# A change to a kernel

A Trainium2 kernel in Tile for eight cores. Each change is traced through the code before it is run; then its result is given, and at the end why.

## The inputs

From the reference program:

~~~python
D_MODEL = 1024
BATCH = 1
SEQ = 256
DEPTH = 2
N_MIXERS = 2
ALPHA = (2 * DEPTH) ** 0.25
BETA = (8 * DEPTH) ** -0.25
LN_EPS = 1e-5
D_FF = 2816
GM_WIDTH = 3 * D_MODEL
GM_CHUNK = 128
GM_GROUPS = 16
GM_GCH = GM_WIDTH // GM_GROUPS
HEAD_DIM = 64
N_HEADS = D_MODEL // HEAD_DIM
N_KV = 4
HPG = N_HEADS // N_KV
CMP_BLOCK = 32
CMP_STRIDE = 16
CMP_HIDDEN = 256
SLC_BLOCK = 64
SLC_TOP = 16
WINDOW = 512
Q_BLOCK = 128
ROPE_THETA = 10000.0
NEG = -1e30
NSA_COLS = N_HEADS * HEAD_DIM + 6 * N_KV * HEAD_DIM + 3 * N_HEADS
kernel_name = 'hybrid_gmlp_nsa_macaron_deepnorm'
_first_inputs = setup_float32
_narrow_inputs = setup_float32
_drawn_inputs = setup_float32
def setup_float32(seed: int = 0) -> dict:
    key = jax.random.key(0)
    kx, k0, k1 = jax.random.split(key, 3)
    out = {'x': jax.random.normal(kx, (BATCH, SEQ, D_MODEL), jnp.float32)}
    out.update(_layer(k0, 'l0_', 0))
    out.update(_layer(k1, 'l1_', 1))
    return out
def setup_float32(seed=0):
    import zlib
    import numpy as np
    out = dict(_first_inputs(seed))
    spreads = {}
    factors = {'l0_ln1_g': 5.372,
     'l0_ln1_b': 5.1,
     'l0_gm_ln_g': 8.0,
     'l0_gm_ln_b': 8.0,
     'l0_ln2_g': 5.856,
     'l0_ln2_b': 5.371,
     'l0_ln3_g': 5.567,
     'l0_ln3_b': 5.403,
     'l1_ln1_g': 5.599,
     'l1_ln1_b': 5.219,
     'l1_nsa_cmp_pe_k': 8.0,
     'l1_nsa_cmp_w1_k': 2.751,
     'l1_nsa_cmp_pe_v': 19.074,
     'l1_ln2_g': 28.674,
     'l1_ln2_b': 27.176,
     'l1_ln3_g': 31.964,
     'l1_ln3_b': 30.361}
    for name, (base, spread) in spreads.items():
        noise = np.random.default_rng([zlib.crc32(name.encode()), seed]).standard_normal(out[name].shape)
        drawn = base * np.exp(spread * noise) if base else spread * noise
        out[name] = __import__('jax').numpy.asarray(drawn.astype(out[name].dtype))
    for name, factor in factors.items():
        out[name] = (out[name] * factor).astype(out[name].dtype)
    return out
def setup_float32(seed=0):
    out = dict(_narrow_inputs(seed))
    wider = {'l1_ln2_g': 4.68, 'l1_ln2_b': 4.68, 'l1_ln3_g': 6.34, 'l1_ln3_b': 6.35}
    for name, times in wider.items():
        mean = out[name].mean()
        out[name] = (mean + times * (out[name] - mean)).astype(out[name].dtype)
    return out
def setup_float32(seed=0):
    import zlib
    import numpy as np
    out = dict(_drawn_inputs(seed))
    spreads = {}
    factors = {}
    for name, (base, spread) in spreads.items():
        noise = np.random.default_rng([zlib.crc32(name.encode()), seed]).standard_normal(out[name].shape)
        drawn = base * np.exp(spread * noise) if base else spread * noise
        out[name] = __import__('jax').numpy.asarray(drawn.astype(out[name].dtype))
    for name, factor in factors.items():
        out[name] = (out[name] * factor).astype(out[name].dtype)
    return out
def setup_inputs():
    return {k: jnp.asarray(v).astype(jnp.bfloat16) for k, v in setup_float32(0).items()}
~~~

## The kernel

This version passes the check below.

~~~python
import math
import ml_dtypes
import numpy as np
import concourse.bass as bass
from concourse import mybir
BF = mybir.dt.bfloat16
FH = mybir.dt.float16
F32 = mybir.dt.float32
ACT = mybir.ActivationFunctionType
ALU = mybir.AluOpType
AX = mybir.AxisListType
ENG = mybir.EngineType
GROUPS = [list(range(8))]
ALPHA = 4.0 ** 0.25
EPS = 1e-5
NSUB = 6
CORES = ("core_a", "core_b", "hbm")
def input_shard_spec():
    spec = {}
    for l in (0, 1):
        for f in (1, 2):
            spec[f"l{l}_ffn{f}_w_out"] = (CORES, None)
    spec["l0_gm_ln_g"] = (CORES,)
    spec["l0_gm_ln_b"] = (CORES,)
    spec["l0_gm_w_s"] = (CORES, None, None)
    spec["l0_gm_b_s"] = (CORES, None)
    spec["l0_gm_w_out"] = (CORES, None)
    spec["l1_nsa_w_out"] = (CORES, None)
    return spec
def _consts():
    p = np.arange(128)
    eye = np.eye(128, dtype=np.float32)
    causal = np.where(p[None, :] <= p[:, None], 0.0, -1e30).astype(np.float32)
    n = np.arange(16)
    cm = []
    for x in (0, 1):
        t = 128 * x + p
        ok = (16 * n + 31)[None, :] <= t[:, None]
        ok &= (n < 15)[None, :]
        cm.append(np.tile(np.where(ok, 0.0, -1e30).astype(np.float32), (1, 2)))
    tril = (p[None, :] <= p[:, None]).astype(np.float32)
    cb = np.concatenate([causal, causal, cm[0], cm[1], tril], axis=1)
    ce = np.concatenate([eye, 0.5 * eye], axis=1)
    bm = ((p[:, None] // 8) == (p[None, :] // 8)).astype(np.float32) / 8.0
    cs = np.concatenate([bm, np.zeros((128, 1)), np.full((128, 1), EPS), np.full((128, 1), -0.5)], axis=1)
    freq = (10000.0 ** (-np.arange(32, dtype=np.float32) / np.float32(32))).astype(np.float32)
    cols = []
    for x in (0, 1):
        ang = (128 * x + p).astype(np.float32)[:, None] * freq[None, :]
        c, s = np.cos(ang), np.sin(ang)
        c64 = np.concatenate([c, c], axis=1)
        s64 = np.concatenate([-s, s], axis=1)
        cols.append(np.concatenate([0.125 * c64, 0.125 * c64, c64, c64], axis=1))
        cols.append(np.concatenate([0.125 * s64, 0.125 * s64, s64, s64], axis=1))
    angc = (16 * n + 31).astype(np.float32)[None, :] * freq[p % 32][:, None]
    cols += [np.cos(angc), np.sin(angc)]
    cols.append((p >= 31).astype(np.float32)[:, None])
    cf = np.concatenate(cols, axis=1).astype(np.float32)
    return ce.astype(ml_dtypes.bfloat16), cb.astype(ml_dtypes.bfloat16), cs.astype(np.float32), cf
NEED = {0: 0, 1: 7, 2: 13, 3: 19, 4: 33, 5: 39}
PACE = {("R", 0, 0): 2, ("R", 0, 1): 2, ("G", 0, 0): 3, ("G", 0, 1): 1}
for _i in (2, 3, 4, 5):
    for _X in (0, 1):
        PACE["R", _i, _X] = 3
FFN_AT = {-1: 1, 2: 1, 3: 1, 7: 1}
AT = {1: {-1: 1, 2: 1, 4: 1, 5: 1}, 2: FFN_AT, 3: FFN_AT, 4: {-1: 1, 0: 1, 1: 1, 2: 1}, 5: FFN_AT}
class Kern:
    def __init__(self, tc, ins, outs):
        self.tc, self.nc, self.ins, self.out = tc, tc.nc, ins, outs[0]
    def mm(self, out, lhsT, rhs, start, stop):
        return self.nc.tensor.matmul(out, lhsT, rhs, start=start, stop=stop)
    def ps(self, shape, dt=F32, tag="mm"):
        return self.psum[tag].tile(shape, dt, name=tag, tag=tag)
    def wk(self, shape, dt, tag):
        pool = self.work1 if tag in ("ra", "rb", "hx", "hq", "pexp", "pb", "pT", "pc", "gsq", "gz", "gwr", "part0", "part1", "gv0", "gv1", "gu0", "gu1") else self.work
        return pool.tile(shape, dt, name=tag, tag=tag)
    def load(self, out, in_):
        d = self.nc.sync.dma_start(out=out, in_=in_)
        if self.gate is not None:
            info = mybir.DependencyInfo(mybir.DependencyClass.Sync, mybir.DependencyReason.DATA)
            self.tc.add_manual_dep(d.ins, self.gate.ins.name, info, reason="paced load")
    def release(self, n, gate):
        self.gate = gate
        for _ in range(min(n, len(self.loads))):
            self.loads.pop(0)()
        self.gate = None
    def ffn_chunks(self, l, f):
        ins, pid = self.ins, self.pid
        src = ins[f"l{l}_ffn{f}_w_in"].rearrange("(a p) f -> p a f", p=128)
        s2 = ins[f"l{l}_ffn{f}_w_out"]
        def win(a, q):
            def go():
                if (a, q) == (0, 0):
                    self.w[f"ffn{l}{f}"] = (self.fw.tile([128, 8, 2, 352], BF, name="wi", tag="wi"),
                                            self.fw.tile([128, 3, 1024], BF, name="wo", tag="wo"))
                wi = self.w[f"ffn{l}{f}"][0]
                self.load(wi[:, a:a + 4, q, :], src[:, a:a + 4, bass.ds(pid * 352 + 2816 * q, 352)])
            return go
        def wo2():
            wo = self.w[f"ffn{l}{f}"][1]
            self.load(wo[:, 0:2, :], s2[0:256, :].rearrange("(a p) f -> p a f", p=128))
            self.load(wo[0:96, 2, :], s2[256:352, :])
        return [win(0, 0), win(0, 1), win(4, 0), win(4, 1), wo2]
    def gm_chunks(self):
        ins, pp, pid = self.ins, self.pers, self.pid
        wv = pp.tile([128, 8, 384], BF, name="gwv")
        wu = pp.tile([128, 8, 384], BF, name="gwu")
        wgo = pp.tile([96, 4, 1024], BF, name="gwo")
        ws = pp.tile([128, 2, 128], BF, name="gws")
        gG = pp.tile([128, 384], BF, name="gG")
        gB = pp.tile([128, 384], BF, name="gB")
        bsr = pp.tile([128, 2, 128], BF, name="bsr")
        self.nc.gpsimd.memset(bsr[:], 0.0)
        src = ins["l0_gm_w_in"].rearrange("(a p) f -> p a f", p=128)
        self.w["gm"] = (wv, wu, wgo, ws, gG, gB, bsr)
        def small():
            self.load(self.cb[:], self.cbd[:, :])
            self.load(ws[:], ins["l0_gm_w_s"].rearrange("g t s -> t g s"))
            self.load(gG[:], ins["l0_gm_ln_g"][:].partition_broadcast(128))
            self.load(gB[:], ins["l0_gm_ln_b"][:].partition_broadcast(128))
            self.load(bsr[0:1, :, :], ins["l0_gm_b_s"][:, :].unsqueeze(0))
        def win(w, a, off):
            return lambda: self.load(w[:, a:a + 4, :], src[:, a:a + 4, bass.ds(pid * 384 + off, 384)])
        return [win(wv, 0, 3072), win(wv, 4, 3072), win(wu, 0, 0), win(wu, 4, 0), small,
                lambda: self.load(wgo[:], ins["l0_gm_w_out"].rearrange("(a p) f -> p a f", p=96))]
    def nsa_chunks(self):
        ins, pp, pid = self.ins, self.pers, self.pid
        wn = pp.tile([128, 8, 648], BF, name="wn")
        src = ins["l1_nsa_w_in"].rearrange("(a p) f -> p a f", p=128)
        grp = pid // 2
        w1 = pp.tile([128, 2, 16, 256], BF, name="w1")
        w2 = pp.tile([128, 2, 2, 64], BF, name="w2")
        pe = pp.tile([16, 2, 128], BF, name="pe")
        wno = pp.tile([128, 1024], BF, name="wno")
        self.w["nsa"] = (wn, w1, w2, pe, wno)
        def q():
            self.load(wn[:, :, 0:128], src[:, :, bass.ds(pid * 128, 128)])
            self.load(wn[:, :, 384:390], src[:, :, bass.ds(pid * 6 + 2560, 6)])
        def kv(j, c0):
            return lambda: self.load(wn[:, :, c0:c0 + 64], src[:, :, bass.ds(grp * 64 + 1024 + 256 * j, 64)])
        def small():
            for k, c in enumerate("kv"):
                self.load(pe[:, k, :], ins[f"l1_nsa_cmp_pe_{c}"].rearrange("(j l) d -> j (l d)", l=2))
                self.load(w2[:, k], ins[f"l1_nsa_cmp_w2_{c}"].rearrange("(b p) d -> p b d", p=128))
        def cw(k, h):
            s1 = ins[f"l1_nsa_cmp_w1_{'kv'[k]}"].rearrange("(j l) d h -> (l d) j h", l=2)
            return lambda: self.load(w1[:, k, h:h + 8, :], s1[:, h:h + 8, :])
        return [small] + [cw(k, h) for k in (0, 1) for h in (0, 8)] + [q] + \
            [kv(j, c0) for j, c0 in ((0, 392), (1, 520), (2, 128), (4, 192), (3, 256), (5, 320))] + \
            [lambda: self.load(self.cf[:], self.cfd[:, :]), lambda: self.load(wno[:], ins["l1_nsa_w_out"][:, :])]
    def lnp_chunk(self, i):
        def go():
            l, k = i // 3, i % 3 + 1
            for j, w in enumerate(("g", "b")):
                src = self.ins[f"l{l}_ln{k}_{w}"].rearrange("(g c) -> g c", c=128)
                src = src.unsqueeze(0).broadcast_to([16, 8, 128])
                self.load(self.lnp[:, 2 * i + j, :], src)
        return go
    def setup(self):
        nc, ins, pp = self.nc, self.ins, self.pers
        self.pid = nc.sync.partition_id()
        self.gate = None
        self.w = {}
        ce_np, cb_np, cs_np, cf_np = _consts()
        ced = nc.inline_tensor(ce_np, name="kce")
        csd = nc.inline_tensor(cs_np, name="kcs")
        self.cbd = nc.inline_tensor(cb_np, name="kcb")
        self.cfd = nc.inline_tensor(cf_np, name="kcf")
        ce = pp.tile([128, ce_np.shape[1]], BF, name="ce")
        cs = pp.tile([128, cs_np.shape[1]], F32, name="cs")
        self.cb = pp.tile([128, cb_np.shape[1]], BF, name="cb")
        self.cf = pp.tile([128, cf_np.shape[1]], F32, name="cf")
        self.lnp = pp.tile([128, 12, 128], BF, name="lnp")
        xt = pp.tile([128, 2, 1024], BF, name="xt")
        xres = pp.tile([128, 2, 128], BF, name="xres")
        x = ins["x"]
        nc.scalar.preload_act_table(ACT.Silu)
        nc.scalar.dma_start(out=ce[:], in_=ced[:, :])
        f01 = self.ffn_chunks(0, 1)
        nc.sync.dma_start(out=xt[:, 0, :], in_=x[0, 0:128, :])
        f01[0]()
        f01[1]()
        nc.sync.dma_start(out=xt[:, 1, :], in_=x[0, 128:256, :])
        f01[2]()
        f01[3]()
        f01[4]()
        for X in (0, 1):
            nc.scalar.dma_start(
                out=xres[:, X, :],
                in_=x[0][bass.ds(nc.scalar.partition_id() * 16 + 128 * X, 16), :].rearrange("t (g c) -> (t g) c", c=128))
        nc.scalar.dma_start(out=cs[:], in_=csd[:, :])
        self.lnp_chunk(0)()
        self.loads = self.gm_chunks()
        self.loads.insert(5, self.lnp_chunk(1))
        f02 = self.ffn_chunks(0, 2)
        self.loads += f02 + [self.lnp_chunk(2)] + self.ffn_chunks(1, 1) + [self.lnp_chunk(3)] + self.nsa_chunks() + \
            [self.lnp_chunk(4)] + self.ffn_chunks(1, 2) + [self.lnp_chunk(5)]
        self.nload = len(self.loads)
        self.ident = ce[:, 0:128]
        self.halfI = ce[:, 128:256]
        self.identh = pp.tile([128, 128], FH, name="identh")
        self.causal2 = self.cb[:, 0:256].rearrange("p (h s) -> p h s", h=2)
        self.cmask = [self.cb[:, 256 + 32 * X:288 + 32 * X].rearrange("p (h n) -> p h n", h=2) for X in (0, 1)]
        self.tril = self.cb[:, 320:448]
        self.bm = cs[:, 0:128]
        self.epsc = cs[:, 128:130]
        self.mhalf = cs[:, 130:131]
        self.cos = [self.cf[:, 512 * X:256 + 512 * X] for X in (0, 1)]
        self.sin = [self.cf[:, 256 + 512 * X:512 + 512 * X] for X in (0, 1)]
        self.cosc = self.cf[:, 1024:1040]
        self.sinc = self.cf[:, 1040:1056]
        self.anym = self.cf[:, 1056:1057]
        warm = pp.tile([128, 512], BF, name="warm")
        nc.vector.memset(warm[:], 0.0)
        self.warm = warm
        self.heat(10)
        nc.vector.tensor_copy(self.identh[:], self.ident)
        self.xt, self.xres = xt, xres
        self.x0T = pp.tile([128, 2, 8, 128], BF, name="x0T")
        self.res = [None, None]
    def heat(self, n):
        wp = self.ps([128, 512])
        for _ in range(n):
            self.mm(wp[:], self.warm[:, 0:128], self.warm[:], True, True)
    def xT0(self, X):
        nc = self.nc
        tp = self.ps([128, 8, 128], BF, "s")
        for g in range(8):
            nc.tensor.transpose(tp[:, g, :], self.xt[:, X, g * 128:(g + 1) * 128], self.ident)
        nc.vector.tensor_copy(self.x0T[:, X, 0:4, :], tp[:, 0:4, :])
        nc.scalar.copy(self.x0T[:, X, 4:8, :], tp[:, 4:8, :])
    def split_residual(self, xf, X):
        nc = self.nc
        hi = self.wk([128, 128], BF, f"rhi{X}")
        lo = self.wk([128, 128], BF, f"rlo{X}")
        nc.scalar.mul(hi[:], xf, ALPHA)
        nc.vector.scalar_tensor_tensor(lo[:], xf, ALPHA, hi[:], ALU.mult, ALU.subtract)
        self.res[X] = (hi, lo)
    def xs(self, i, X, g):
        if i == 0:
            return self.x0T[:, X, g, :]
        if i in (1, 4):
            return self.ag[i - 1][X][:].rearrange("p r (t g) -> p (r t) g", g=8)[:, :, g]
        return self.ag[i - 1][X][:, :, g * 16:(g + 1) * 16]
    def bcast(self, dst, src, **kw):
        sem = self.sems[self.nsem]
        self.nsem += 1
        n = self.cc.remote_dma_broadcast_einops(dst, src, remote_sem=sem, **kw)
        self.cc.wait_inc(sem, n, acquire=[dst])
    def rsdt(self, i):
        return FH if i < 5 else BF
    def rsv(self, i, X):
        ap = self.rs[i][X][:]
        return ap if i < 5 else ap.bitcast(BF)
    def out_proj(self, i, X, terms):
        nc = self.nc
        part = self.wk([128, 1024], self.rsdt(i), f"part{X}")
        o = [self.ps([128, 256]) for _ in range(4)]
        nt = len(terms)
        first = nt - 1 if nt == 3 else nt // 2
        order = [(n, k) for n in (0, 1) for k in range(first)] + [(n, k) for n in (0, 1) for k in range(first, nt)] +             [(n, k) for n in (2, 3) for k in range(nt)]
        for q, (n, k) in enumerate(order):
            l, r = terms[k]
            self.mm(o[n][:], l, r[:, n * 256:(n + 1) * 256], k == 0, k == nt - 1)
            if k == nt - 1:
                c = n * 256
                if n % 2:
                    g = nc.scalar.copy(part[:, c:c + 256], o[n][:])
                else:
                    nc.vector.tensor_copy(part[:, c:c + 256], o[n][:])
            if q % 2 and q < len(order) - 1:
                yield
        self.bcast(self.rsv(i, X), part[:], rearrange="R (S t) (g c) -> S (t g) R c", sizes={"t": 16, "g": 8})
        self.release(PACE.get(("R", i, X), 2), g)
    def hmul(self, h, hT, b):
        nc = self.nc
        m = (128, 128, 96)[b]
        sg = self.wk([128, 128], F32, "sg")
        nc.scalar.activation(sg[0:m], h[0][0:m], ACT.Silu)
        nc.vector.tensor_mul(hT[0:m, b, :], sg[0:m], h[1][0:m])
    def ffn(self, i, X, l, f):
        wi, wo = self.w[f"ffn{l}{f}"]
        hT = self.wk([128, 3, 128], BF, f"hT{X}")
        for b in range(3):
            m = (128, 128, 96)[b]
            h = [self.ps([128, 128]), self.ps([128, 128])]
            for q in range(2):
                for g in range(8):
                    self.mm(h[q][0:m, :], wi[:, g, q, b * 128:b * 128 + m], self.xs(i, X, g), g == 0, g == 7)
                if q == 0:
                    yield
            self.hmul(h, hT, b)
            yield
        terms = [(hT[0:m, b, :], wo[0:m, b, :]) for b, m in enumerate((128, 128, 96))]
        yield from self.out_proj(i, X, terms)
    def ffn0_in(self, X, a):
        wi, _ = self.w["ffn01"]
        if a == 0:
            self.h0 = getattr(self, "h0", {})
            self.h0[X] = [self.ps([128, 2, 128], F32, t) for t in (("mm", "mm", "mm"), ("mm", "mm", "y"))[X]]
        for q in range(2):
            for b in range(3):
                m = (128, 128, 96)[b]
                for g in range(a, a + 4):
                    self.mm(self.h0[X][b][0:m, q, :], wi[:, g, q, b * 128:b * 128 + m], self.xs(0, X, g),
                            g == 0 and q == 0, g == 7 and q == 1)
    def ffn0_out(self, X):
        _, wo = self.w["ffn01"]
        hT = self.wk([128, 3, 128], BF, f"hT{X}")
        for b in range(3):
            self.hmul([self.h0[X][b][:, q, :] for q in (0, 1)], hT, b)
        yield from self.out_proj(0, X, [(hT[0:m, b, :], wo[0:m, b, :]) for b, m in enumerate((128, 128, 96))])
    def gm_pre(self):
        nc = self.nc
        wv, wu, wgo, ws, gG, gB, bsr = self.w["gm"]
        wm = self.pers.tile([128, 2, 128], BF, name="gwm")
        self.gwT = self.pers.tile([128, 2, 128], BF, name="gwT")
        for g in range(2):
            nc.vector.tensor_mul(wm[:, g, :], ws[:, g, :], self.tril)
        tp = self.ps([128, 2, 128], BF, "s")
        for g in range(2):
            nc.tensor.transpose(tp[:, g, :], wm[:, g, :], self.ident)
        nc.vector.tensor_copy(self.gwT[:], tp[:])
        self.one0 = self.pers.tile([128, 96], BF, name="one0")
        nc.gpsimd.memset(self.one0[:], 0.0)
        nc.gpsimd.memset(self.one0[0:1, :], 1.0)
    def gm(self, i, X):
        nc = self.nc
        wv, wu, wgo, ws, gG, gB, bsr = self.w["gm"]
        vp = self.ps([128, 384])
        for g in range(8):
            self.mm(vp[:], self.xs(i, X, g), wv[:, g, :], g == 0, g == 7)
            if g == 3:
                yield
        v = self.wk([128, 384], F32, f"gv{X}")
        st = self.wk([128, 2], F32, f"gst{X}")
        sq = self.wk([128, 384], F32, "gsq")
        nc.scalar.activation(v[:], vp[:], ACT.Gelu_apprx_tanh, accum_out=st[:, 0:1])
        gt = nc.vector.scalar_tensor_tensor(sq[:], v[:], 1.0, v[:], ALU.mult, ALU.mult, accum_out=st[:, 1:2])
        self.bcast(self.gst[X][:], st[:], repeat="R p f -> S p R f")
        self.release(PACE.get(("S", i, X), 1), gt)
        yield
        up = self.ps([96, 4, 128])
        for j in range(4):
            for g in range(8):
                self.mm(up[:, j, :], wu[:, g, j * 96:(j + 1) * 96], self.xs(i, X, g), g == 0, g == 7)
            if j == 2:
                s2 = self.wk([128, 2], F32, "gs2")
                nc.vector.tensor_reduce(s2[:], self.gst[X][:].rearrange("p r k -> p k r"), AX.X, ALU.add)
                mu = self.wk([128, 1], F32, "gmu")
                nc.vector.tensor_scalar(mu[:], s2[:, 0:1], 1.0 / 3072, None, ALU.mult)
                e2 = self.wk([128, 1], F32, "ge2")
                nc.vector.tensor_scalar(e2[:], s2[:, 1:2], 1.0 / 3072, EPS, ALU.mult, ALU.add)
                va = self.wk([128, 1], F32, "gva")
                nc.vector.scalar_tensor_tensor(va[:], mu[:], mu[:, 0:1], e2[:], ALU.mult, ALU.subtract, reverse1=True)
                rs = self.wk([128, 1], F32, "grs")
                nc.gpsimd.tensor_tensor(rs[:], va[:], self.mhalf, ALU.pow)
                nc.vector.scalar_tensor_tensor(v[:], v[:], mu[:, 0:1], gG[:], ALU.subtract, ALU.mult)
                z = self.wk([128, 384], FH, "gz")
                nc.vector.tensor_scalar(z[:], v[:], rs[:, 0:1], None, ALU.mult)
            if j == 0 and X == 0:
                self.gm_pre()
            if j < 3:
                yield
        u = self.wk([96, 4, 128], F32, f"gu{X}")
        nc.scalar.activation(u[:], up[:], ACT.Gelu_apprx_tanh)
        sp = self.ps([96, 4, 128])
        for j in range(4):
            cs = slice(j * 96, (j + 1) * 96)
            self.mm(sp[:, j, :], gB[:, cs], self.gwT[:, j // 2, :], j == 0, False)
            self.mm(sp[:, j, :], self.one0[:], bsr[:, j // 2, :], False, False)
        yield
        for j in range(4):
            cs = slice(j * 96, (j + 1) * 96)
            self.mm(sp[:, j, :], z[:, cs], self.gwT[:, j // 2, :], False, j == 3)
        uv = self.wk([96, 4, 128], BF, f"guv{X}")
        for j in (0, 2):
            nc.vector.tensor_mul(uv[:, j:j + 2, :], sp[:, j:j + 2, :], u[:, j:j + 2, :])
        yield
        yield from self.out_proj(i, X, [(uv[:, j, :], wgo[:, j, :]) for j in range(4)])
    def nsa_pre(self):
        nc, pp = self.nc, self.pers
        wn, w1, w2, pe, wno = self.w["nsa"]
        for c0 in (392, 520):
            nc.gpsimd.tensor_copy(wn[:, :, c0 + 64:c0 + 128], wn[:, :, c0:c0 + 64])
        peT = pp.tile([128, 2, 16], BF, name="peT")
        tp = self.ps([128, 2, 16], BF, "s")
        for k in range(2):
            nc.tensor.transpose(tp[:, k, :], pe[:, k, :], self.ident[0:16, 0:16])
        nc.vector.tensor_copy(peT[:], tp[:])
        bp = self.ps([128, 4], F32, "s")
        for k in range(2):
            for hb in range(2):
                for j in range(16):
                    self.mm(bp[:, 2 * k + hb:2 * k + hb + 1], w1[:, k, j, hb * 128:(hb + 1) * 128],
                            peT[:, k, j:j + 1], j == 0, j == 15)
        self.cbias = pp.tile([128, 4], F32, name="cbias")
        nc.vector.tensor_copy(self.cbias[:], bp[:])
        self.w2kd = pp.tile([128, 2, 2, 64], BF, name="w2kd")
        self.w2kr = pp.tile([128, 2, 2, 64], BF, name="w2kr")
        self.w2v = pp.tile([128, 2, 64], BF, name="w2v")
        nc.gpsimd.tensor_scalar(self.w2v[:], w2[:, 1], 0.5, None, ALU.mult)
        for h in range(2):
            nc.gpsimd.tensor_scalar(self.w2kd[:, :, h, :], w2[:, 0], 0.5, None, ALU.mult)
            nc.gpsimd.tensor_scalar(self.w2kr[:, :, h, 0:32], w2[:, 0, :, 32:64], -0.5, None, ALU.mult)
            nc.gpsimd.tensor_scalar(self.w2kr[:, :, h, 32:64], w2[:, 0, :, 0:32], 0.5, None, ALU.mult)
        def zt(shape, name, dt=BF):
            t = pp.tile(shape, dt, name=name)
            nc.gpsimd.memset(t[:], 0.0)
            return t
        self.KC2 = pp.tile([128, 2, 256], BF, name="KC2")
        self.hk = zt([128, 2, 16], "hk", FH)
        self.hv = zt([128, 2, 2, 32], "hv", FH)
        self.Kc = zt([128, 2, 16], "Kc", FH)
        self.vbd = zt([128, 128], "vbd")
        self.pcm = [zt([128, 128], f"pcm{X}") for X in (0, 1)]
        self.KS = pp.tile([128, 2, 2, 2, 128], FH, name="KS")
        self.VS = zt([128, 2, 2, 2, 128], "VS")
        self.rt = [zt([128, 5, 128], f"rt{X}", FH) for X in (0, 1)]
    def nsa(self, i, X):
        nc = self.nc
        wn, w1, w2, pe, wno = self.w["nsa"]
        pr = self.ps([128, 512])
        for g in range(8):
            self.mm(pr[:, 0:390], self.xs(i, X, g), wn[:, g, 0:390], g == 0, g == 7)
        yield
        kc = self.ps([128, 2, 128])
        for k in range(2):
            for g in range(8):
                self.mm(kc[:, k, :], wn[:, g, 392 + 128 * k:520 + 128 * k], self.xs(i, X, g), g == 0, g == 7)
        rt = self.rt[X]
        ra = self.wk([128, 4, 64], F32, "ra")
        rb = self.wk([128, 4, 64], F32, "rb")
        pv = pr[:, 0:256].rearrange("p (h d) -> p h d", d=64)
        sn = self.sin[X].rearrange("p (h d) -> p h d", d=64)
        nc.vector.tensor_mul(ra[:], pv, self.cos[X].rearrange("p (h d) -> p h d", d=64))
        nc.vector.tensor_mul(rb[:, :, 0:32], pv[:, :, 32:64], sn[:, :, 0:32])
        nc.vector.tensor_mul(rb[:, :, 32:64], pv[:, :, 0:32], sn[:, :, 32:64])
        nc.vector.tensor_add(rt[:, 0, :], ra[:, 0:2, :].rearrange("p h d -> p (h d)"), rb[:, 0:2, :].rearrange("p h d -> p (h d)"))
        rk = rt[:, 1:5, :].rearrange("p (b h) d -> p b h d", h=2)
        for h in range(2):
            nc.vector.tensor_add(rk[:, :, h, 64 * h:64 * h + 64], ra[:, 2:4, :], rb[:, 2:4, :])
        vv = pr[:, 256:384].rearrange("p (b d) -> p b d", d=64)
        for h in range(2):
            nc.scalar.copy(self.VS[:, :, X, h, 64 * h:64 * h + 64], vv)
        sig = self.wk([128, 2, 3], F32, "sig")
        nc.scalar.activation(sig[:], pr[:, 384:390].rearrange("p (h b) -> p h b", b=3), ACT.Tanh, scale=0.5)
        nc.vector.tensor_scalar(sig[:], sig[:], 0.5, 0.5, ALU.mult, ALU.add)
        if X == 0:
            nc.vector.tensor_scalar(sig[:, :, 0], sig[:, :, 0], self.anym, None, ALU.mult)
        nc.scalar.copy(self.KC2[0:64, :, 128 * X:128 * X + 128], kc[0:64])
        if X == 0:
            nc.scalar.copy(self.KC2[64:128, :, 0:127], kc[64:128, :, 1:128])
        else:
            nc.scalar.copy(self.KC2[64:128, :, 127:255], kc[64:128])
        tp = self.ps([128, 5, 128], FH)
        for s in range(5):
            nc.tensor.transpose(tp[:, s, :], rt[:, s, :], self.identh[:])
        qT = self.wk([128, 128], FH, "qT")
        nc.vector.tensor_copy(qT[:], tp[:, 0, :])
        nc.vector.tensor_copy(self.KS[:, 0, X], tp[:, 1:3, :])
        nc.scalar.copy(self.KS[:, 1, X], tp[:, 3:5, :])
        yield
        n0, cnt = ((0, 7), (7, 8))[X]
        hp = self.ps([128, 4, 16])
        for k in range(2):
            for hb in range(2):
                for j in range(16):
                    a = 16 * n0 + 2 * j
                    self.mm(hp[:, 2 * k + hb, 0:cnt], w1[:, k, j, hb * 128:(hb + 1) * 128],
                            self.KC2[:, k, a:a + 16 * (cnt - 1) + 1:16], j == 0, j == 15)
        sc = []
        for b in range(2):
            s = self.ps([128, 2, 256])
            for kb in range(X + 1):
                ks = s[:, :, kb * 128:(kb + 1) * 128]
                self.mm(ks, qT[:], self.KS[:, b, kb], True, kb < X)
                if kb == X:
                    self.mm(ks, self.ident, self.causal2, False, True)
            sc.append(s)
        yield
        nk = 128 * (X + 1)
        hx = self.wk([128, 4, 16], F32, "hx")
        hq = self.wk([128, 4, 16], F32, "hq")
        c4 = (slice(None), slice(None), slice(0, cnt))
        nc.vector.tensor_tensor(hx[c4], hp[c4], self.cbias[:].unsqueeze(2).to_broadcast([128, 4, cnt]), ALU.add)
        nc.vector.tensor_mul(hq[c4], hx[c4], hx[c4])
        nc.vector.tensor_scalar(hq[c4], hq[c4], 0.044715, 1.0, ALU.mult, ALU.add)
        nc.vector.tensor_mul(hq[c4], hq[c4], hx[c4])
        nc.scalar.activation(hq[c4], hq[c4], ACT.Tanh, scale=0.7978845608028654)
        nc.vector.scalar_tensor_tensor(self.hk[:, :, n0:n0 + cnt], hq[:, 0:2, 0:cnt], 1.0, hx[:, 0:2, 0:cnt], ALU.add, ALU.mult)
        for h in range(2):
            nc.vector.scalar_tensor_tensor(self.hv[:, :, h, n0:n0 + cnt], hq[:, 2:4, 0:cnt], 1.0, hx[:, 2:4, 0:cnt], ALU.add, ALU.mult)
        nm = self.wk([128, 3, 2], F32, "nm")
        sm = self.wk([128, 2, 3], F32, "sm")
        pe_ = self.wk([128, 2, 2, 256], F32, "pexp")
        for b in range(2):
            nc.vector.tensor_reduce(nm[:, 1 + b, :], sc[b][:, :, 0:nk], AX.X, ALU.max, negate=True)
            for h in range(2):
                nc.scalar.activation(pe_[:, b, h, 0:nk], sc[b][:, h, 0:nk], ACT.Exp, bias=nm[:, 1 + b, h:h + 1],
                                     accum_out=sm[:, h, 1 + b:2 + b])
        ck = self.ps([128, 2, 16])
        for q, wq in enumerate((self.w2kd, self.w2kr)):
            for hb in range(2):
                self.mm(ck[:, q, :], wq[:, hb].rearrange("p h d -> p (h d)"), self.hk[:, hb, :], hb == 0, hb == 1)
        cv = self.ps([64, 64])
        for hb in range(2):
            self.mm(cv[:], self.hv[:, hb].rearrange("p h n -> p (h n)"), self.w2v[:, hb, :], hb == 0, hb == 1)
        k1 = self.wk([128, 16], F32, "k1")
        k2 = self.wk([128, 16], F32, "k2")
        nc.vector.tensor_mul(k1[:], ck[:, 0, :], self.cosc)
        nc.vector.tensor_mul(k2[:], ck[:, 1, :], self.sinc)
        for h in range(2):
            hs = slice(64 * h, 64 * h + 64)
            nc.vector.tensor_add(self.Kc[hs, h, :], k1[hs], k2[hs])
            nc.scalar.copy(self.vbd[32 * h:32 * h + 32, 64 * h:64 * h + 64], cv[32 * h:32 * h + 32, :])
        scc = self.ps([128, 2, 16])
        self.mm(scc[:], qT[:], self.Kc[:], True, False)
        self.mm(scc[:], self.ident, self.cmask[X], False, True)
        yield
        nc.vector.tensor_reduce(nm[:, 0, :], scc[:], AX.X, ALU.max, negate=True)
        pc = self.wk([128, 2, 16], F32, "pc")
        for h in range(2):
            nc.scalar.activation(pc[:, h, :], scc[:, h, :], ACT.Exp, bias=nm[:, 0, h:h + 1], accum_out=sm[:, h, 0:1])
        r = self.wk([128, 2, 3], F32, "rr")
        nc.vector.reciprocal(r[:], sm[:])
        nc.vector.tensor_mul(r[:], r[:], sig[:])
        pb = self.wk([128, 2, 2, 256], BF, "pb")
        for b in range(2):
            for h in range(2):
                nc.vector.tensor_scalar(pb[:, b, h, 0:nk], pe_[:, b, h, 0:nk], r[:, h, 1 + b:2 + b], None, ALU.mult)
        for h in range(2):
            nc.vector.tensor_scalar(self.pcm[X][:, 32 * h:32 * h + 16], pc[:, h, :], r[:, h, 0:1], None, ALU.mult)
        tiles = [(b, h, kb) for b in range(2) for h in range(2) for kb in range(X + 1)]
        t1 = self.ps([128, len(tiles), 128], BF)
        t2 = self.ps([128, 128], BF, "s")
        for k, (b, h, kb) in enumerate(tiles):
            nc.tensor.transpose(t1[:, k, :], pb[:, b, h, kb * 128:(kb + 1) * 128], self.ident)
        nc.tensor.transpose(t2[:], self.pcm[X][:], self.ident)
        pT = self.wk([128, 9, 128], BF, "pT")
        half = len(tiles) // 2
        nc.vector.tensor_copy(pT[:, 0:half, :], t1[:, 0:half, :])
        nc.scalar.copy(pT[:, half:2 * half, :], t1[:, half:2 * half, :])
        nc.vector.tensor_copy(pT[:, 8, :], t2[:])
        yield
        op = self.ps([128, 128])
        for k, (b, h, kb) in enumerate(tiles):
            self.mm(op[:], self.VS[:, b, kb, h, :], pT[:, k, :], k == 0, False)
        self.mm(op[:], self.vbd[:], pT[:, 8, :], False, True)
        oT = self.wk([128, 128], BF, "oT")
        nc.vector.tensor_copy(oT[:], op[:])
        yield
        yield from self.out_proj(i, X, [(oT[:], wno[:])])
    def ln(self, i, X, last):
        nc = self.nc
        y = self.ps([128, 128], F32, "y")
        hi, lo = self.res[X]
        self.mm(y[:], self.ident, hi[:], True, False)
        self.mm(y[:], self.ident, lo[:], False, False)
        yield
        lam = self.ident if i in (1, 4) else self.halfI
        rs = self.rsv(i, X)
        for r in range(8):
            self.mm(y[:], lam, rs[:, r, :], False, r == 7)
        bst = self.wk([128, 6], F32, "bst")
        sums = self.wk([128, 2], F32, "sums")
        nc.vector.bn_stats(bst[:], y[:])
        nc.vector.bn_aggr(sums[:], bst[:])
        nc.vector.scalar_tensor_tensor(sums[:, 1:2], sums[:, 0:1], sums[:, 0:1], sums[:, 1:2], ALU.mult, ALU.add)
        st = self.ps([128, 2], F32, "s")
        self.mm(st[:], self.bm, self.epsc, True, False)
        yield
        self.mm(st[:], self.bm, sums[:], False, True)
        mu = self.wk([128, 1], F32, "mu")
        nc.vector.tensor_copy(mu[:], st[:, 0:1])
        va = self.wk([128, 1], F32, "va")
        nc.vector.scalar_tensor_tensor(va[:], mu[:], mu[:, 0:1], st[:, 1:2], ALU.mult, ALU.subtract, reverse1=True)
        rstd = self.wk([128, 1], F32, "rstd")
        nc.gpsimd.tensor_tensor(rstd[:], va[:], self.mhalf, ALU.pow)
        z = self.wk([128, 128], F32, "z")
        nc.vector.scalar_tensor_tensor(z[:], y[:], st[:, 0:1], self.lnp[:, 2 * i, :], ALU.subtract, ALU.mult)
        xb = self.wk([128, 128], BF if last else FH, "xbl" if last else "xb")
        nc.vector.scalar_tensor_tensor(xb[:], z[:], rstd[:, 0:1], self.lnp[:, 2 * i + 1, :], ALU.mult, ALU.add)
        yield
        if last:
            self.bcast(self.fin[X][:], xb[:], repeat="R p f -> S p R f")
            dst = self.out[0, X * 128:(X + 1) * 128, :].rearrange("(r t) (g c) -> (t g) r c", t=16, c=128)
            nc.sync.dma_start(out=dst, in_=self.fin[X][:])
            return
        tp = self.ps([128, 128], FH, "s")
        nc.tensor.transpose(tp[:], xb[:], self.identh[:])
        xo = self.wk([128, 128], FH, f"xo{X}")
        if i in (0, 3):
            gt = nc.vector.tensor_copy(xo[:], tp[:])
        else:
            gt = nc.vector.tensor_copy(xo[:].rearrange("c (g t) -> c g t", g=8), tp[:].rearrange("c (t g) -> c g t", g=8))
        self.bcast(self.ag[i][X][:], xo[:], repeat="R p f -> S p R f")
        self.release(PACE.get(("G", i, X), 1), gt)
        yield
        xf = self.wk([128, 128], F32, "xf")
        nc.vector.scalar_tensor_tensor(xf[:], z[:], rstd[:, 0:1], self.lnp[:, 2 * i + 1, :], ALU.mult, ALU.add)
        self.split_residual(xf[:], X)
        yield
    def stage(self, i, X):
        if X == 0:
            self.release(NEED[i] - (self.nload - len(self.loads)), None)
        if i == 1:
            return self.gm(i, X)
        if i == 4:
            return self.nsa(i, X)
        return self.ffn(i, X, i // 3, 1 + (i % 3) // 2)
    def run(self):
        nc = self.nc
        def weave(main, side, at):
            for k in [-1] + list(range(99)):
                if k >= 0 and next(main, 0) == 0:
                    break
                for _ in range(at.get(k, 0)):
                    next(side, None)
            for _ in side:
                pass
        last = NSUB - 1
        self.xT0(0)
        self.ffn0_in(0, 0)
        self.xT0(1)
        self.ffn0_in(1, 0)
        self.ffn0_in(0, 4)
        weave(self.ffn0_out(0), iter(()), {})
        self.ffn0_in(1, 4)
        for X in (0, 1):
            self.split_residual(self.xres[:, X, :], X)
        weave(self.ffn0_out(1), iter(()), {})
        pre = {1: self.gm_pre, 3: self.nsa_pre}
        table = {0: ACT.Gelu_apprx_tanh, 1: ACT.Silu, 3: ACT.Exp, 4: ACT.Silu}
        carry = self.ln(0, 0, last == 0)
        next(carry)
        next(carry)
        if 0 < last:
            nc.scalar.preload_act_table(table[0])
        self.heat(8)
        next(carry)
        self.heat(6)
        next(carry)
        self.heat(8)
        for _ in carry:
            pass
        for i in range(1, NSUB):
            at = AT[i]
            weave(self.stage(i, 0), self.ln(i - 1, 1, False), at)
            weave(self.stage(i, 1), self.ln(i, 0, i == last), at)
            if i in table and i < last:
                nc.scalar.preload_act_table(table[i])
            if i == 3 and last > 3:
                self.nsa_pre()
        for _ in self.ln(last, 1, True):
            pass
    def go(self):
        tc, nc = self.tc, self.nc
        with tc.sbuf_pool(name="pers", bufs=1) as self.pers, tc.sbuf_pool(name="work", bufs=2) as self.work, \
                tc.sbuf_pool(name="fw", bufs=3) as self.fw, tc.sbuf_pool(name="work1", bufs=1) as self.work1, \
                tc.psum_pool(name="pmm", bufs=5) as pmm, tc.psum_pool(name="py", bufs=1) as py, \
                tc.psum_pool(name="psm", bufs=2) as psm:
            self.psum = {"mm": pmm, "y": py, "s": psm}
            pp = self.pers
            two = [[pp.tile([128, 8, 128], FH, name=f"rs{i}{X}") for X in (0, 1)] for i in range(2)]
            self.rs = [two[i % 2] for i in range(NSUB)]
            twog = [[pp.tile([128, 8, 128], FH, name=f"ag{i}{X}") for X in (0, 1)] for i in range(2)]
            self.ag = [twog[i % 2] for i in range(NSUB - 1)]
            self.fin = [pp.tile([128, 8, 128], BF, name=f"fin{X}") for X in (0, 1)]
            self.gst = [pp.tile([128, 8, 2], F32, name=f"gstr{X}") for X in (0, 1)]
            shared = [t[:] for row in two + twog for t in row] + [t[:] for t in self.fin]
            n = 4 * NSUB
            if NSUB > 1:
                shared += [t[:] for t in self.gst]
                n += 2
            with tc.collective(replica_groups=GROUPS, shared_outs=shared, sems=n) as self.cc:
                self.sems, self.nsem = self.cc.sems, 0
                with tc.manual_schedule(engines={ENG.PE, ENG.Activation, ENG.DVE, ENG.Pool, ENG.SP}):
                    self.setup()
                    self.run()
def kernel(tc, ins, outs):
    Kern(tc, ins, outs).go()
~~~

## The check

Each version is built for the chip and then run in the instruction-level simulator with its race detector on. The run must end, and the outputs must be finite and agree with the reference within bounds. A version can fail by a data race, a semaphore race, a deadlock, NaN or inf, wrong values, a read of memory that it has not written, or a refusal by the build. The simulator fills memory that was never written with NaN and refuses most reads of bytes that still belong to an earlier tile. Tile gives a tile its slot at its first write; tiles of one tag take their slots in the order in which the code first writes them, while other ready work may be reordered; a deadlock over slots is found when the kernel is built.

## Change 1, to the kernel above

~~~diff
--- before.py
+++ after.py
@@ -41,8 +41,8 @@
     tril = (p[None, :] <= p[:, None]).astype(np.float32)
     cb = np.concatenate([causal, causal, cm[0], cm[1], tril], axis=1)
     ce = np.concatenate([eye, 0.5 * eye], axis=1)
-    bm = ((p[:, None] // 8) == (p[None, :] // 8)).astype(np.float32) / 8.0
-    cs = np.concatenate([bm, np.zeros((128, 1)), np.full((128, 1), EPS), np.full((128, 1), -0.5)], axis=1)
+    bm = ((p[:, None] // 8) == (p[None, :] // 8)).astype(np.float32) * 4.0
+    cs = np.concatenate([bm, np.zeros((128, 1)), np.full((128, 1), 128.0 * EPS), np.full((128, 1), -0.5)], axis=1)
     freq = (10000.0 ** (-np.arange(32, dtype=np.float32) / np.float32(32))).astype(np.float32)
     cols = []
     for x in (0, 1):
@@ -62,7 +62,7 @@
 for _i in (2, 3, 4, 5):
     for _X in (0, 1):
         PACE["R", _i, _X] = 3
-FFN_AT = {-1: 1, 2: 1, 3: 1, 7: 1}
+FFN_AT = {-1: 1, 3: 1, 6: 1, 12: 1}
 AT = {1: {-1: 1, 2: 1, 4: 1, 5: 1}, 2: FFN_AT, 3: FFN_AT, 4: {-1: 1, 0: 1, 1: 1, 2: 1}, 5: FFN_AT}
 class Kern:
     def __init__(self, tc, ins, outs):
@@ -218,6 +218,7 @@
         self.xt, self.xres = xt, xres
         self.x0T = pp.tile([128, 2, 8, 128], BF, name="x0T")
         self.res = [None, None]
+        self.lnG = [None, None]
     def heat(self, n):
         wp = self.ps([128, 512])
         for _ in range(n):
@@ -258,7 +259,9 @@
         o = [self.ps([128, 256]) for _ in range(4)]
         nt = len(terms)
         first = nt - 1 if nt == 3 else nt // 2
-        order = [(n, k) for n in (0, 1) for k in range(first)] + [(n, k) for n in (0, 1) for k in range(first, nt)] +             [(n, k) for n in (2, 3) for k in range(nt)]
+        e = 3 if nt == 3 else 2
+        order = [(n, k) for n in range(e) for k in range(first)] + [(n, k) for n in range(e) for k in range(first, nt)]
+        order += [(n, k) for n in range(e, 4) for k in range(nt)]
         for q, (n, k) in enumerate(order):
             l, r = terms[k]
             self.mm(o[n][:], l, r[:, n * 256:(n + 1) * 256], k == 0, k == nt - 1)
@@ -287,8 +290,8 @@
             for q in range(2):
                 for g in range(8):
                     self.mm(h[q][0:m, :], wi[:, g, q, b * 128:b * 128 + m], self.xs(i, X, g), g == 0, g == 7)
-                if q == 0:
-                    yield
+                    if g == 3 or (g == 7 and q == 0):
+                        yield
             self.hmul(h, hT, b)
             yield
         terms = [(hT[0:m, b, :], wo[0:m, b, :]) for b, m in enumerate((128, 128, 96))]
@@ -555,6 +558,8 @@
         nc = self.nc
         y = self.ps([128, 128], F32, "y")
         hi, lo = self.res[X]
+        self.lnG[X] = self.wk([128, 128], BF, f"lnG{X}")
+        nc.gpsimd.tensor_scalar(self.lnG[X][:], self.lnp[:, 2 * i, :], 64.0, 0.0, ALU.mult, ALU.add)
         self.mm(y[:], self.ident, hi[:], True, False)
         self.mm(y[:], self.ident, lo[:], False, False)
         yield
@@ -563,22 +568,26 @@
         for r in range(8):
             self.mm(y[:], lam, rs[:, r, :], False, r == 7)
         bst = self.wk([128, 6], F32, "bst")
-        sums = self.wk([128, 2], F32, "sums")
+        sq = self.wk([128, 2], F32, "sq")
         nc.vector.bn_stats(bst[:], y[:])
-        nc.vector.bn_aggr(sums[:], bst[:])
-        nc.vector.scalar_tensor_tensor(sums[:, 1:2], sums[:, 0:1], sums[:, 0:1], sums[:, 1:2], ALU.mult, ALU.add)
+        nc.vector.scalar_tensor_tensor(sq[:], bst[:, 1::3], 64.0, bst[:, 1::3], ALU.mult, ALU.mult)
         st = self.ps([128, 2], F32, "s")
         self.mm(st[:], self.bm, self.epsc, True, False)
         yield
-        self.mm(st[:], self.bm, sums[:], False, True)
-        mu = self.wk([128, 1], F32, "mu")
-        nc.vector.tensor_copy(mu[:], st[:, 0:1])
+        self.mm(st[:], self.bm, bst[:, 1:3], False, False)
+        self.mm(st[:], self.bm, bst[:, 4:6], False, False)
+        for q in (0, 1):
+            self.mm(st[:, 1:2], self.bm, sq[:, q:q + 1], False, q == 1)
         va = self.wk([128, 1], F32, "va")
-        nc.vector.scalar_tensor_tensor(va[:], mu[:], mu[:, 0:1], st[:, 1:2], ALU.mult, ALU.subtract, reverse1=True)
+        m64 = self.wk([128, 1], F32, "m64")
+        nc.vector.tensor_copy(m64[:], st[:, 0:1])
+        nc.vector.scalar_tensor_tensor(va[:], m64[:], m64[:, 0:1], st[:, 1:2], ALU.mult, ALU.subtract, reverse1=True)
         rstd = self.wk([128, 1], F32, "rstd")
         nc.gpsimd.tensor_tensor(rstd[:], va[:], self.mhalf, ALU.pow)
+        mu = self.wk([128, 1], F32, "mu")
+        nc.vector.tensor_scalar(mu[:], m64[:], 1.0 / 64, None, ALU.mult)
         z = self.wk([128, 128], F32, "z")
-        nc.vector.scalar_tensor_tensor(z[:], y[:], st[:, 0:1], self.lnp[:, 2 * i, :], ALU.subtract, ALU.mult)
+        nc.vector.scalar_tensor_tensor(z[:], y[:], mu[:, 0:1], self.lnG[X][:], ALU.subtract, ALU.mult)
         xb = self.wk([128, 128], BF if last else FH, "xbl" if last else "xb")
         nc.vector.scalar_tensor_tensor(xb[:], z[:], rstd[:, 0:1], self.lnp[:, 2 * i + 1, :], ALU.mult, ALU.add)
         yield
@@ -595,7 +604,7 @@
         else:
             gt = nc.vector.tensor_copy(xo[:].rearrange("c (g t) -> c g t", g=8), tp[:].rearrange("c (t g) -> c g t", g=8))
         self.bcast(self.ag[i][X][:], xo[:], repeat="R p f -> S p R f")
-        self.release(PACE.get(("G", i, X), 1), gt)
+        self.release(PACE.get(("G", i, X), 0), gt)
         yield
         xf = self.wk([128, 128], F32, "xf")
         nc.vector.scalar_tensor_tensor(xf[:], z[:], rstd[:, 0:1], self.lnp[:, 2 * i + 1, :], ALU.mult, ALU.add)
~~~

### Trace

1. Hunks in order.
   - `_consts`: `bm` entries 1/8 become 4.0, and the eps column becomes `128.0 * EPS` (tile `cs`, same width).
   - `FFN_AT`: side steps at -1, 3, 6, 12.
   - `setup`: `self.lnG = [None, None]`.
   - `out_proj`: `e` accumulators opened first, 3 when `nt == 3`, else 2 (tag `mm`).
   - `ffn`: an extra yield at `g == 3` in both `q`.
   - `ln`: new tags `lnG0`/`lnG1`, `sq`, `m64`; `sums` and `bn_aggr` gone; `st` built from four more matmuls; `mu` and `z` rewritten.
   - `ln` end: `release` default for "G" goes from 1 to 0.

2. Do the statistics still agree? With `bst` as count, mean, M2 for even and for odd elements (64 each), columns 1 and 4 are means. The Trainium skill does not say this layout. On that reading `st[:,0]` = 4·Σ over 8 partitions of (mean_e + mean_o) = 64·mean. `st[:,1]` = 4·Σ(M2 + 64·mean²) = 4096·E[x²], plus 8·4·128·EPS = 4096·EPS. `va` = `st[:,1]` − `m64`² = 4096·(var + eps), so `rstd` is 1/64 of the true value. `lnG` holds 64·g, an exact power-of-two scaling in bf16, and `mu` is `m64`/64. The factors cancel.

3. Does the split accumulation in `st` lose a partial sum? `self.mm(st[:], self.bm, self.epsc, True, False)` starts both columns. The later four all pass start False, so the Trainium skill's PSUM rule makes each add where the bit is set. Column 0 is in no matmul that passes stop; the skill states that on hardware `last_mm` has no observable effect, and that hardware allows a synchronised read mid-group. Operands are fp32 on 4-byte offsets. Nothing is lost.

4. Are the new operands legal and is there space? `nc.gpsimd.tensor_scalar` reads `lnp` and writes `lnG`, both SBUF. `sq` reads `bst` twice, with the same partitions. `z` takes one PSUM tensor (`y`), one SBUF tensor, and a pointer scalar now in SBUF. Growth is about 1 KiB per partition (2 tags × 2 buffers × 256 B), against a total of roughly 198 KB out of 208 KiB. That fits.

5. Can `out_proj` starve on slots with three open accumulators? `mm` has 5 banks. For `ffn0_out(0)`, `h0[0]` and `h0[1]` hold 3 + 2, and `hmul` reads out `h0[0]` first, freeing three. `o[0]` to `o[2]` take them; `o[3]` is first written after all three finish, and waits only for the copy of `o[0]` to `part`. With `nt` 4 or 1, `e` is 2 and the order is as before. No cycle appears.

6. Does the yield shift break the weave? `ffn` now yields 4 times per `b`, 12 in total, then in `out_proj`. The side generator is drained by `for _ in side: pass`, so each `ln` passed as the side of a weave is traced whole within that weave whatever the indices. The one `y` bank is thus passed from one `ln` to the next in order.

7. What does the "G" default of 0 do to load counts? The list `self.loads` in order, counting from 1:
   - 1 to 4 gm wins, 5 small, 6 `lnp_chunk(1)`, 7 `wgo`;
   - 8 to 12 ffn02, 13 lnp 2, 14 to 18 ffn11, 19 lnp 3;
   - nsa: 20 small, 21 to 24 `cw`, 25 `q`, 26 `kv(0, 392)`, 27 `kv(1, 520)`, 28 to 31 other kv, 32 `cf`, 33 `wno`;
   - 34 lnp 4, 35 to 39 ffn12, 40 lnp 5.
   These match `NEED` (7, 13, 19, 33, 39).

8. Running the releases after the change: R(0,0) 2, R(0,1) 2 → 4; G(0,0) is explicit 3 → 7; G(0,1) explicit 1 → 8; S(1,0) 1 → 9; R(1,0) 2 → 11; S(1,1) 1 → 12; G(1,0) 0; R(1,1) 2 → 14. At i=2, `NEED` 13 is met; G(1,1) 0; R(2,0) 3 → 17; G(2,0) 0; R(2,1) 3 → 20. At i=3, `NEED` 19 is met; G(2,1) 0; R(3,0) 3 → 23; G(3,0) 0; R(3,1) 3 → 26. With the old default, five more (G(1,0), G(1,1), G(2,0), G(2,1), G(3,0)) gave 31.

9. Who reads nsa weights at that point? After the i=3 weaves comes `if i == 3 and last > 3: self.nsa_pre()`, before `stage(4, 0)` tops up to 33. It runs `for c0 in (392, 520): nc.gpsimd.tensor_copy(wn[:, :, c0 + 64:c0 + 128], wn[:, :, c0:c0 + 64])`. For `c0` = 392 the source is load 26, issued. For `c0` = 520 the source is load 27, not issued. `wn` is a persistent tile, and no other line writes columns 520 to 583 earlier: `q` writes 0 to 127 and 384 to 389. Load 27 is traced only in `release(33 - 26)`, after the copy, so dependency tracking makes it follow the read rather than precede it. Other reads in `nsa_pre` (`pe`, `w2`, `w1`: loads 20 to 24) are covered.

10. Does anything repair columns 584 to 647 later? No load writes them; `kc` for `k` = 1 uses `wn[:, g, 520:648]`, so the unwritten contents would reach rows 64 to 127 of `kc`, then `KC2`. The read itself is the first event.

11. Remaining early reads: `lnG` reads `lnp` at the first step of `ln(i, X)`. Chunks 1, 2 and 3 (loads 6, 13, 19) are issued at counts 11, 17, 23; chunk 4 (load 34) is issued by R(4,0), 33 → 36; chunk 5 (load 40) by R(5,0), 39 → 40. Each is traced before its reader.

12. Weighing: the arithmetic, banks and slots hold. The reduced pacing leaves 26 loads issued when `nsa_pre` needs 27, on every schedule, because trace order fixes it. The expected failure is a read of never-written columns of `wn`; NaN would be its consequence downstream.

Verdict before the run: it reads memory that it has not written, or goes out of bounds (chance of passing: 4 in 100).

### Result

The version read memory that it had not written, or went out of bounds.

~~~text
concourse.bass_interp.WorkerFailure: Worker process crashed during simulation: 1 (exit code 1), 2 (exit code 1), 3 (exit code 1), 4 (exit code 1), 5 (exit code 1), 6 (exit code 1), 7 (exit code 1), 8 (exit code 1)
Worker 1 raised RuntimeError: Attempt to read data for sbuf tensor wn_170 (id: 34) accessed memory that's uninitialized
(The other workers' errors are in this exception's `raised`, and on stderr.)
~~~

## Trying a fix

Step 9 found this: the message's `wn_170` is the tile `wn`, whose columns 520 to 583 `nsa_pre` reads with 26 loads issued, one short of load 27. The repair tops the count up to 27 before that call, and keeps the "G" default of 0.

~~~diff
--- before.py
+++ after.py
@@ -661,4 +661,5 @@
                 nc.scalar.preload_act_table(table[i])
             if i == 3 and last > 3:
+                self.release(27 - (self.nload - len(self.loads)), None)
                 self.nsa_pre()
         for _ in self.ln(last, 1, True):
~~~

Load 27 is now traced before the Pool copy, which waits for it. `stage(4, 0)` then issues six loads instead of seven, and 36, 39 and 40 follow unchanged. No tile or slot is added. The remaining risk is a fault that the crash hid, above all the column layout assumed for `bst` and the 64-fold factors; the recount of both sums comes out consistent, so passing is likely. Chance of passing: 90 in 100.

The patched version passed the check.

The run confirms that issuing load 27 before `nsa_pre` removes the unwritten read, and that the values then agree with the reference; the patched version was not run on a chip. It cures the fault and adds no further order. Load 27 goes out with gate `None`, as it also did in the top-up of `stage(4, 0)` without the patch. Setting `PACE["R", 3, 1]` to 4 would also bring the count to 27, with a gate.

## Why change 1 failed

The deciding rule comes from the message: memory that was never written may as a rule not be read by a copy like the one in `nsa_pre`. Tile orders a load and a read by their place in the trace, so a load traced after its reader cannot supply it. Before the change no top-up stood in front of `nsa_pre`; the five releases under the "G" default of 1 had brought the count from 26 to 31.

A chip would be harmed too (not run): the code copies stale bytes to columns 584 to 647, which feed `kc` and `KC2`.

The trace in hindsight. The forecast was right, by the right cause. Step 8 with step 9 decided it. Two steps hold a false detail. One is step 11, "loads 6, 13, 19) are issued at counts 11, 17, 23". Load 6 goes out in the release that brings the count to 7, load 13 at 14 and load 19 at 20; 11, 17 and 23 are the counts when the `ln` that reads them begins. Its conclusion stands. The other is step 8, which puts G(0,1) before S(1,0): the weave traces S(1,0) first, bringing the count to 8, and G(0,1) then brings it to 9; the total of 26 is unchanged. The failing run stops at the `wn` read, before any output is compared, so it settles nothing about the arithmetic of step 2; the patched version keeps those lines and its values agree with the reference.

To carry over. When a change lowers how many queued loads each step releases, add up the loads issued before every reader that runs ahead of the next catch-up release, and compare with that reader's position in the queue.
